# A change to a kernel

A Trainium2 kernel in Tile for eight cores. Each change is traced through the code before it is run; then its result is given, and at the end why.

## The reference

~~~python
import jax, jax.numpy as jnp
from jax import lax
import numpy as np
D_MODEL = 1024
BATCH = 1
SEQ = 2048
DEPTH = 2
CHUNK = 64
PLE_DIM = 256
N_A = DEPTH // 2
N_B = DEPTH - N_A
POOL_WINDOWS = (2, 4, 8, 16)
N_POOL_GROUPS = len(POOL_WINDOWS)
POOL_GROUP_DIM = D_MODEL // N_POOL_GROUPS
POOL_WMAX = max(POOL_WINDOWS)
SB_HEADS = 16
SB_HEAD_DIM = D_MODEL // SB_HEADS
SB_SCALE = SB_HEAD_DIM ** -0.5
Q_BLOCK = 128
EPS = 1e-6
kernel_name = "yoco_pool_stickbreaking_hybrid"
def rms_norm(x, g):
    xf = x.astype(jnp.float32)
    y = xf * lax.rsqrt(jnp.mean(xf * xf, axis=-1, keepdims=True) + EPS)
    return (y * g.astype(jnp.float32)).astype(x.dtype)
def pool_mixer(h, w_in, w_group, scale, w_out):
    B, S, _ = h.shape
    u, z = jnp.split(h @ w_in, 2, axis=-1)
    u = u.reshape(B, S, N_POOL_GROUPS, POOL_GROUP_DIM)
    uf = u.astype(jnp.float32)
    cs = jnp.cumsum(uf, axis=1)
    cs_ext = jnp.pad(cs, ((0, 0), (POOL_WMAX, 0), (0, 0), (0, 0)))
    pos1 = jnp.arange(1, S + 1)
    means = []
    for g, w in enumerate(POOL_WINDOWS):
        lo = cs_ext[:, POOL_WMAX - w: POOL_WMAX - w + S, g]
        cnt = jnp.minimum(pos1, w).astype(jnp.float32)[None, :, None]
        means.append((cs[:, :, g] - lo) / cnt)
    pooled = (jnp.stack(means, axis=2) - uf).astype(h.dtype)
    mixed = jnp.einsum('bsgc,gcd->bsgd', pooled, w_group).reshape(B, S, D_MODEL) * scale
    return (mixed * jax.nn.silu(z)) @ w_out
def split_heads(t):
    B, S, _ = t.shape
    return t.reshape(B, S, SB_HEADS, SB_HEAD_DIM).transpose(0, 2, 1, 3)
def stick_breaking_attention(q, k, v):
    S = q.shape[2]
    outs = []
    for blk in range(S // Q_BLOCK):
        t0 = blk * Q_BLOCK
        L = t0 + Q_BLOCK
        logits = jnp.einsum('bhtd,bhsd->bhts', q[:, :, t0:L], k[:, :, :L]).astype(jnp.float32) * SB_SCALE
        t_idx = t0 + jnp.arange(Q_BLOCK)[:, None]
        s_idx = jnp.arange(L)[None, :]
        mask = s_idx < t_idx
        log_keep = jnp.where(mask, jax.nn.log_sigmoid(-logits), 0.0)
        later = lax.cumsum(log_keep, axis=log_keep.ndim - 1, reverse=True) - log_keep
        log_a = jax.nn.log_sigmoid(logits) + later
        a = jnp.where(mask, jnp.exp(log_a), 0.0)
        outs.append(jnp.einsum('bhts,bhsd->bhtd', a.astype(v.dtype), v[:, :, :L]))
    return jnp.concatenate(outs, axis=2)
def setup_float32(seed: int = 0) -> dict:
    key = jax.random.key(0)
    ks = jax.random.split(key, 20)
    D, C = D_MODEL, POOL_GROUP_DIM
    f32 = jnp.float32
    def nrm(k, shape, fan_in, gain=1.0):
        return jax.random.normal(k, shape, f32) * (gain * fan_in ** -0.5)
    def gain(k, shape):
        return 1.0 + 0.05 * jax.random.normal(k, shape, f32)
    return {
        "x": jax.random.normal(ks[0], (BATCH, SEQ, D), f32),
        "p": jax.random.normal(ks[1], (DEPTH, BATCH, SEQ, PLE_DIM), f32),
        "a_norm": gain(ks[2], (N_A, D)),
        "a_w_in": nrm(ks[3], (N_A, D, 2 * D), D),
        "a_w_group": nrm(ks[4], (N_A, N_POOL_GROUPS, C, C), C),
        "a_scale": gain(ks[5], (N_A, D)),
        "a_w_out": nrm(ks[6], (N_A, D, D), D, 0.5),
        "kv_norm": gain(ks[7], (D,)),
        "w_kv": nrm(ks[8], (D, 2 * D), D),
        "k_norm": gain(ks[9], (SB_HEAD_DIM,)),
        "b_norm": gain(ks[10], (N_B, D)),
        "b_w_in": nrm(ks[11], (N_B, D, 2 * D), D),
        "b_q_norm": gain(ks[12], (N_B, SB_HEAD_DIM)),
        "b_w_out": nrm(ks[13], (N_B, D, D), D, 0.5),
        "ple_w": nrm(ks[14], (DEPTH, PLE_DIM, D), PLE_DIM, 0.5),
        "ple_gate_w": nrm(ks[15], (DEPTH, D, D), D),
    }
def reference_float32(x, p, a_norm, a_w_in, a_w_group, a_scale, a_w_out, kv_norm, w_kv, k_norm,
              b_norm, b_w_in, b_q_norm, b_w_out, ple_w, ple_gate_w):
    B, S, _ = x.shape
    k_sh = v_sh = None
    for i in range(DEPTH):
        if i < N_A:
            h = rms_norm(x, a_norm[i])
            x = x + pool_mixer(h, a_w_in[i], a_w_group[i], a_scale[i], a_w_out[i])
        else:
            j = i - N_A
            if j == 0:
                kv_in = rms_norm(x, kv_norm)
                k_all, v_all = jnp.split(kv_in @ w_kv, 2, axis=-1)
                k_sh = rms_norm(split_heads(k_all), k_norm)
                v_sh = split_heads(v_all)
            h = rms_norm(x, b_norm[j])
            q, z = jnp.split(h @ b_w_in[j], 2, axis=-1)
            q = rms_norm(split_heads(q), b_q_norm[j])
            o = stick_breaking_attention(q, k_sh, v_sh)
            o = o.transpose(0, 2, 1, 3).reshape(B, S, D_MODEL)
            x = x + (o * jax.nn.silu(z)) @ b_w_out[j]
        x = x + (p[i] @ ple_w[i]) * jax.nn.sigmoid(x @ ple_gate_w[i])
    return x
_drawn_inputs = setup_float32
def setup_float32(seed=0):
    import zlib
    import numpy as np
    out = dict(_drawn_inputs(seed))
    spreads = {}
    factors = {'a_norm': 3.169,
     'a_scale': 4.426,
     'kv_norm': 6.002,
     'k_norm': 8.0,
     'b_norm': 5.954,
     'b_q_norm': 8.0}
    for name, (base, spread) in spreads.items():
        noise = np.random.default_rng([zlib.crc32(name.encode()), seed]).standard_normal(out[name].shape)
        drawn = base * np.exp(spread * noise) if base else spread * noise
        out[name] = __import__('jax').numpy.asarray(drawn.astype(out[name].dtype))
    for name, factor in factors.items():
        out[name] = (out[name] * factor).astype(out[name].dtype)
    return out
def setup_inputs():
    return {k: jnp.asarray(v).astype(jnp.bfloat16) for k, v in setup_float32(0).items()}
def reference(**inputs):
    out = reference_float32(**{k: v.astype(jnp.float32) for k, v in inputs.items()})
    return jax.tree.map(lambda v: v.astype(jnp.bfloat16), out)
~~~

## The kernel

This version passes the check below.

~~~python
import numpy as np
import ml_dtypes
import concourse.bass as bass
import concourse.tile as tile
from concourse import mybir
from contextlib import ExitStack
F32 = mybir.dt.float32
BF16 = mybir.dt.bfloat16
F16 = mybir.dt.float16
I32 = mybir.dt.int32
ACT = mybir.ActivationFunctionType
ALU = mybir.AluOpType
AX = mybir.AxisListType
PSUM = bass.MemoryType.PSUM
D = 1024
KT = 8
EPS = 1e-6
NC = 8
GROUPS = [list(range(8))]
WINDOWS = (2, 4, 8, 16)
def input_shard_spec() -> dict[str, tuple]:
    return {}
def _band_tables():
    t = np.arange(128)[None, :]
    s = np.arange(128)[:, None]
    k = np.arange(16)[:, None]
    th = np.arange(16)[None, :]
    def one(first):
        main = np.zeros((128, 4, 128), np.float32)
        halo = np.zeros((32, 4, 16), np.float32)
        out = np.zeros((128, 704), np.float32)
        for g, w in enumerate(WINDOWS):
            cnt = np.minimum(t + 1, w) if first else np.full_like(t, w)
            main[:, g] = np.where((s <= t) & (s > t - w), 1.0 / cnt, 0.0) - (s == t)
            if not first:
                halo[16:, g] = np.where(k - 16 > th - w, 1.0 / w, 0.0)
        out[:, 0:512] = main.reshape(128, 512)
        out[:, 512:640] = np.eye(128)
        out[:32, 640:704] = halo.reshape(32, 64)
        return out
    return np.concatenate([one(c == 0) for c in range(NC)], axis=0)
def _const_table():
    ident = np.eye(128, dtype=np.float32)
    flip = ident[::-1].copy()
    p = np.arange(128)[:, None]
    c = np.arange(128)[None, :]
    mask = np.where(c <= p, -1e30, 0.0)
    bf = np.concatenate([ident, mask], axis=1).astype(ml_dtypes.bfloat16).view(np.uint16)
    hf = np.concatenate([ident, flip], axis=1).astype(np.float16).view(np.uint16)
    return np.concatenate([bf, hf], axis=1).view(ml_dtypes.bfloat16)
def kernel(tc: tile.TileContext, ins: dict, outs: list) -> None:
    nc = tc.nc
    out = outs[0]
    bands_d = nc.inline_tensor(_band_tables().astype(np.float16), name="bands")
    const_d = nc.inline_tensor(_const_table(), name="consts")
    pid = nc.sync.partition_id()
    outer, stage_a = ExitStack(), ExitStack()
    def pool(es, name, bufs, **kw):
        return es.enter_context(tc.tile_pool(name=name, bufs=bufs, **kw))
    cp = pool(outer, "const", 1)
    kp = pool(outer, "keep", 1)
    sp = pool(outer, "small", 2)
    b1p = pool(outer, "b1", 2)
    bk = pool(outer, "b1keep", 1)
    psB = pool(outer, "psB", 2, space=PSUM)
    wa = pool(stage_a, "wA", 1)
    aa = pool(stage_a, "actA", 1)
    psA = pool(stage_a, "psA", 3, space=PSUM)
    consts = cp.tile([128, 512], BF16, name="consts_sb")
    nc.scalar.dma_start(out=consts[:], in_=const_d[:, :])
    ident, mask = consts[:, 0:128], consts[:, 128:256]
    ident16, flip16 = consts[:, 256:384].bitcast(F16), consts[:, 384:512].bitcast(F16)
    band_sb = [cp.tile([128, 704], F16, name=f"band{h}") for h in range(2)]
    grow = cp.tile([32, 128], BF16, name="grow")
    hrow = cp.tile([2, 128], BF16, name="hrow")
    for n, src in enumerate([ins["a_norm"][0, :], ins["a_scale"][0, :], ins["b_norm"][0, :], ins["kv_norm"][:]]):
        nc.scalar.dma_start(out=grow[8 * n:8 * n + 8, :], in_=src.rearrange("(kt p) -> kt p", p=128))
    x_sb = [aa.tile([128, D], BF16, name=f"x{h}") for h in range(2)]
    xh_sb = [aa.tile([128, D], BF16, name=f"xo{h}", tag=f"sg{h}") for h in range(2)]
    warm = cp.tile([128, 1], F32, name="warm")
    nc.vector.memset(warm[:], 0.0)
    nc.scalar.activation(warm[:], warm[:], ACT.Sigmoid)
    for h in range(2):
        for q in range(1, 4):
            nc.gpsimd.memset(xh_sb[h][32 * q:32 * q + 32, :], 0.0)
    def load_x(h):
        nc.sync.dma_start(out=x_sb[h][:], in_=ins["x"][0, bass.ds(pid * 128 + 1024 * h, 128), :])
        prev = (pid + 15) % 16
        lo = prev * 128 + 96 if h == 0 else pid * 128 + 992
        nc.sync.dma_start(out=xh_sb[h][0:32, :], in_=ins["x"][0, bass.ds(lo, 32), :])
    def load_w(p_, src, cols, name, splits=1, after=None):
        w = p_.tile([128, src.shape[0] // 128, cols], BF16, tag=name, name=name)
        v = src.rearrange("(kt p) n -> p kt n", p=128)
        step = cols // splits
        for s in range(splits):
            ld = nc.sync.dma_start(out=w[:, :, s * step:(s + 1) * step], in_=v[:, :, s * step:(s + 1) * step])
            if after is not None:
                tc.add_manual_dep(ld.ins, after.ins.name,
                                  mybir.DependencyInfo(mybir.DependencyClass.Sync, mybir.DependencyReason.DATA),
                                  reason="load behind the exchange")
        return w
    load_x(0)
    nc.sync.dma_start(out=band_sb[0][:], in_=bands_d[bass.ds(pid * 128, 128), :])
    w_in = wa.tile([128, KT, 2048], BF16, name="w_in")
    w_in_v = ins["a_w_in"][0].rearrange("(kt p) n -> p kt n", p=128)
    for s in range(4):
        nc.sync.dma_start(out=w_in[:, :, s * 512:(s + 1) * 512], in_=w_in_v[:, :, s * 512:(s + 1) * 512])
        if s == 0:
            load_x(1)
            nc.sync.dma_start(out=band_sb[1][:], in_=bands_d[128:256, :])
    w_grp = wa.tile([128, 4, 2, 256], BF16, name="w_grp")
    nc.sync.dma_start(out=w_grp[:], in_=ins["a_w_group"][0].rearrange("g (ct p) d -> p g ct d", p=128))
    w_out = load_w(wa, ins["a_w_out"][0], D, "w_out", 2)
    p_sb = []
    for h in range(2):
        pt = aa.tile([128, 256], BF16, name=f"p0{h}")
        nc.sync.dma_start(out=pt[:], in_=ins["p"][0, 0, bass.ds(pid * 128 + 1024 * h, 128), :])
        p_sb.append(pt)
    for n, src in enumerate([ins["k_norm"].rearrange("(o h p) -> o h p", o=1, h=1),
                             ins["b_q_norm"].rearrange("o (h p) -> o h p", h=1)]):
        nc.sync.dma_start(out=hrow[n:n + 1, :].rearrange("o (h p) -> o h p", h=2), in_=src.to_broadcast([1, 2, 64]))
    ple0 = load_w(wa, ins["ple_w"][0], D, "ple0")
    gate0 = load_w(wa, ins["ple_gate_w"][0], D, "gate0", 2)
    w4r = bk.tile([128, KT, 512], BF16, name="w4r", tag="kv")
    w4 = kp.tile([128, KT, 512], F16, name="w4")
    for n, (src, off) in enumerate([
        (ins["b_w_in"][0], 0), (ins["w_kv"], 0), (ins["w_kv"], 1024), (ins["b_w_in"][0], 1024),
    ]):
        v = src.rearrange("(kt p) n -> p kt n", p=128)
        nc.sync.dma_start(out=w4r[:, :, n * 128:(n + 1) * 128], in_=v[:, :, bass.ds(pid * 128 + off, 128)])
    ple1 = load_w(kp, ins["ple_w"][1], D, "ple1")
    p1_sb = []
    for h in range(2):
        pt = kp.tile([128, 256], BF16, name=f"p1{h}")
        nc.sync.dma_start(out=pt[:], in_=ins["p"][1, 0, bass.ds(pid * 128 + 1024 * h, 128), :])
        p1_sb.append(pt)
    zeros = cp.tile([128, 1], F32, name="zeros")
    nc.gpsimd.memset(zeros[:], 0.0)
    gps0 = psA.tile([128, 1024], BF16, tag="d0", name="gT")
    nc.tensor.transpose(gps0[:, 0:32], grow[:], ident[0:32, 0:32])
    gains = cp.tile([128, 32], F32, name="gains")
    nc.vector.tensor_copy(gains[:], gps0[:, 0:32])
    a_norm, a_scale = gains[:, 0:8], gains[:, 8:16]
    def rsqrt(ss, n, inv, tag):
        v = sp.tile([128, n], F32, name="rs_v", tag=f"{tag}v")
        nc.vector.tensor_scalar(v[:], ss, inv, EPS, op0=ALU.mult, op1=ALU.add)
        y = sp.tile([128, n], I32, name="rs_y", tag=f"{tag}y")
        nc.vector.tensor_scalar(y[:], v[:].bitcast(I32), -0.5, float(0x5F3759DF), op0=ALU.mult, op1=ALU.add)
        yf = y[:].bitcast(F32)
        t = sp.tile([128, n], F32, name="rs_t", tag=f"{tag}t")
        for _ in range(2):
            nc.vector.scalar_tensor_tensor(t[:], yf, -0.5, v[:], op0=ALU.mult, op1=ALU.mult)
            nc.vector.tensor_tensor(t[:], t[:], yf, op=ALU.mult)
            nc.vector.scalar_tensor_tensor(yf, t[:], 1.5, yf, op0=ALU.add, op1=ALU.mult)
        return yf
    def transposes(src, perm, dst_ps, n=KT):
        for kt in range(n):
            nc.tensor.transpose(dst_ps[:, kt * 128:(kt + 1) * 128], src[:, kt * 128:(kt + 1) * 128], perm)
    class Stream:
        def __init__(self, act, ps, sfx):
            self.act, self.ps, self.sfx = act, ps, sfx
            self.n = 0
        def sb(self, shape, dtype, tag, name=None):
            self.n += 1
            return self.act.tile(shape, dtype, tag=f"{tag}{self.sfx}", name=f"{name or tag}{self.sfx}_{self.n}")
        def d(self, dtype=F32):
            self.n += 1
            return self.ps.tile([128, 512 if dtype == F32 else 1024], dtype, tag=f"d{self.sfx}",
                                name=f"d{self.sfx}_{self.n}")
    def gate_stage(S, xa, pt, ple, gate, res):
        xab = S.sb([128, D], BF16, "xab")
        nc.scalar.copy(xab[:], xa[:])
        tps = S.d(BF16)
        transposes(xab, ident, tps)
        xaT = S.sb([128, KT, 128], BF16, "pooT")
        nc.vector.tensor_copy(xaT[:].rearrange("p a b -> p (a b)"), tps[:])
        pps = S.d(BF16)
        transposes(pt, ident, pps, 2)
        pT = S.sb([128, 2, 128], BF16, "pT")
        nc.scalar.copy(pT[:].rearrange("p a b -> p (a b)"), pps[:, 0:256])
        for n in range(2):
            sl = slice(n * 512, (n + 1) * 512)
            gps = S.d()
            for kt in range(KT):
                nc.tensor.matmul(gps[:], lhsT=xaT[:, kt, :], rhs=gate[:, kt, sl], start=kt == 0, stop=kt == KT - 1)
            sg = S.sb([128, 512], F32, "sg")
            nc.scalar.activation(sg[:], gps[:], ACT.Sigmoid)
            lps = S.d()
            for kt in range(2):
                nc.tensor.matmul(lps[:], lhsT=pT[:, kt, :], rhs=ple[:, kt, sl], start=kt == 0, stop=kt == 1)
            nc.vector.tensor_tensor(sg[:], lps[:], sg[:], op=ALU.mult)
            nc.vector.tensor_tensor(res[:, sl], xa[:, sl], sg[:], op=ALU.add)
    def phase_a(h, S):
        stat = cp.tile([128, 2], F32, name=f"statA{h}")
        nc.vector.memset(stat[:], 1.0)
        junk = S.sb([128, D], BF16, "xab")
        junk2 = S.sb([128, D], BF16, "hn")
        nc.vector.tensor_tensor_reduce(junk[:], x_sb[h][:], x_sb[h][:], 1.0, 0.0, ALU.mult, ALU.add, stat[:, 0:1])
        nc.scalar.activation(junk2[0:32, :], xh_sb[h][0:32, :], ACT.Square, accum_out=stat[0:32, 1:2])
        rA = rsqrt(stat[:], 2, 1.0 / D, f"rA{h}")
        bs = S.sb([128, 704], F16, "xs")
        nc.vector.tensor_scalar(bs[:, 0:640], band_sb[h][:, 0:640], rA[:, 0:1], None, op0=ALU.mult)
        nc.vector.tensor_scalar(bs[:, 640:704], band_sb[h][:, 640:704], rA[:, 1:2], None, op0=ALU.mult)
        hpT = S.sb([128, KT, 512], F16, "hpT")
        for kt in range(KT):
            ps = S.d()
            nc.tensor.matmul(ps[:], lhsT=x_sb[h][:, kt * 128:(kt + 1) * 128], rhs=bs[:, 0:512],
                             start=True, stop=False, skip_group_check=True)
            nc.tensor.matmul(ps[:].rearrange("p (g t) -> p g t", g=4)[:, :, 0:16],
                             lhsT=xh_sb[h][:, kt * 128:(kt + 1) * 128],
                             rhs=bs[:, 640:704].rearrange("p (g t) -> p g t", g=4),
                             start=False, stop=True, skip_group_check=True)
            if kt % 2:
                nc.scalar.activation(hpT[:, kt, :], ps[:], ACT.Copy, scale=a_norm[:, kt:kt + 1])
            else:
                nc.vector.tensor_scalar(hpT[:, kt, :], ps[:], a_norm[:, kt:kt + 1], None, op0=ALU.mult)
        hT = S.sb([128, KT, 128], F16, "hT")
        for q in range(2):
            tps = S.d()
            for kt in range(4 * q, 4 * q + 4):
                nc.tensor.matmul(tps[:, (kt % 4) * 128:(kt % 4) * 128 + 128], lhsT=x_sb[h][:, kt * 128:(kt + 1) * 128],
                                 rhs=bs[:, 512:640], start=True, stop=True)
            nc.vector.tensor_tensor(hT[:, 4 * q:4 * q + 4, :], tps[:].rearrange("p (a b) -> p a b", a=4),
                                    a_norm[:, 4 * q:4 * q + 4].unsqueeze(2).to_broadcast([128, 4, 128]), op=ALU.mult)
        pooT = S.sb([128, KT, 128], F16, "pooT")
        for half in range(2):
            ps = S.d()
            for c in range(4):
                ct = half * 4 + c
                for kt in range(KT):
                    nc.tensor.matmul(ps[:, c * 128:(c + 1) * 128], lhsT=w_in[:, kt, ct * 128:(ct + 1) * 128],
                                     rhs=hpT[:, kt, (ct // 2) * 128:(ct // 2 + 1) * 128],
                                     start=kt == 0, stop=kt == KT - 1)
            nc.scalar.copy(pooT[:, half * 4:half * 4 + 4, :].rearrange("p a b -> p (a b)"), ps[:])
        zs = S.sb([128, KT, 128], F16, "zs")
        for half in range(2):
            ps = S.d()
            for c in range(4):
                ct = half * 4 + c
                for kt in range(KT):
                    nc.tensor.matmul(ps[:, c * 128:(c + 1) * 128],
                                     lhsT=w_in[:, kt, 1024 + ct * 128:1024 + (ct + 1) * 128],
                                     rhs=hT[:, kt, :], start=kt == 0, stop=kt == KT - 1)
            zsl = zs[:, half * 4:half * 4 + 4, :]
            nc.scalar.activation(zsl.rearrange("p a b -> p (a b)"), ps[:], ACT.Sigmoid)
            for c in range(4):
                ct = half * 4 + c
                nc.vector.scalar_tensor_tensor(zs[:, ct, :], ps[:, c * 128:(c + 1) * 128],
                                               a_scale[:, ct:ct + 1], zs[:, ct, :], op0=ALU.mult, op1=ALU.mult)
        yT = S.sb([128, KT, 128], F16, "hT")
        for half in range(2):
            ps = S.d()
            for c in range(4):
                dt_ = half * 4 + c
                g, dd = dt_ // 2, dt_ % 2
                for ct in range(2):
                    nc.tensor.matmul(ps[:, c * 128:(c + 1) * 128], lhsT=w_grp[:, g, ct, dd * 128:(dd + 1) * 128],
                                     rhs=pooT[:, 2 * g + ct, :], start=ct == 0, stop=ct == 1)
            nc.vector.tensor_tensor(yT[:, half * 4:half * 4 + 4, :].rearrange("p a b -> p (a b)"), ps[:],
                                    zs[:, half * 4:half * 4 + 4, :].rearrange("p a b -> p (a b)"), op=ALU.mult)
        xa = S.sb([128, D], F32, "xa")
        for n in range(2):
            ps = S.d()
            for kt in range(KT):
                nc.tensor.matmul(ps[:], lhsT=yT[:, kt, :], rhs=w_out[:, kt, n * 512:(n + 1) * 512],
                                 start=kt == 0, stop=kt == KT - 1)
            nc.vector.tensor_tensor(xa[:, n * 512:(n + 1) * 512], ps[:], x_sb[h][:, n * 512:(n + 1) * 512], op=ALU.add)
        x1 = kp.tile([128, D], F32, name=f"x1{h}")
        gate_stage(S, xa, p_sb[h], ple0, gate0, x1)
        return x1
    def phase_a_tail(h, S, x1):
        st = sp.tile([128, 1], F32, name=f"st{h}", tag=f"st{h}")
        junk = S.sb([128, D], BF16, "xab")
        nc.scalar.activation(junk[:], x1[:], ACT.Square, accum_out=st[:])
        r1 = rsqrt(st[:], 1, 1.0 / D, f"r1{h}")
        xn = S.sb([128, D], F16, "hn")
        nc.vector.tensor_scalar(xn[:], x1[:], r1[:, 0:1], None, op0=ALU.mult)
        tps = S.d(F16)
        transposes(xn, flip16, tps)
        xs = kp.tile([128, D], F16, name=f"xs{h}")
        nc.scalar.copy(xs[:], tps[:])
        return xs
    def exchange(dst, src, pattern, kind):
        with tc.collective(replica_groups=GROUPS, shared_outs=[dst], sems=1) as cc:
            (recv,) = cc.sems
            inc = cc.remote_dma_broadcast_einops(dst, src, remote_sem=recv, **{kind: pattern})
            cc.wait_inc(recv, inc, acquire=[dst], expected_ns=6500)
    for n in range(4):
        for kt in range(KT):
            gi = 16 if n in (0, 3) else 24
            nc.gpsimd.tensor_scalar(w4[:, kt, n * 128:(n + 1) * 128], w4r[:, kt, n * 128:(n + 1) * 128],
                                    gains[:, gi + kt:gi + kt + 1], 1.0, op0=ALU.mult, op1=ALU.mult)
    kv = bk.tile([128, 2, 16, 128], F16, name="kv", tag="kv")
    kT, vv = kv[:, 0], kv[:, 1]
    qp = bk.tile([128, 16, 2, 128], F16, name="qp")
    zz = bk.tile([128, 16, 128], F16, name="zz")
    qkn = [bk.tile([128, 2, 3, 128], F16, name=f"qkn{n}") for n in range(2)]
    for n in range(2):
        nc.gpsimd.memset(qkn[n][:], 0.0)
    xall = [kp.tile([128, 8, D], F16, name="xall0", tag="xall0"), None]
    x1s = [None, None]
    def b1_project(g):
        h = g // 4
        raw = b1p.tile([128, 2, 256], F32, name=f"raw{g}", tag="raw")
        sq = b1p.tile([128, 2, 256], F32, name=f"sq{g}", tag="sq")
        for a in range(2):
            i = 2 * g + a
            slot = 15 - i
            ps = psB.tile([128, 512], F32, tag="d", name=f"b{g}{a}")
            for kt in range(KT):
                mm = nc.tensor.matmul(ps[:], lhsT=xall[h][:, i % 8, kt * 128:(kt + 1) * 128], rhs=w4[:, kt, :],
                                 start=kt == 0, stop=kt == KT - 1)
            nc.scalar.copy(raw[:, a, :], ps[:, 0:256])
            nc.scalar.activation(sq[:, a, :], ps[:, 0:256], ACT.Square)
            nc.scalar.copy(vv[:, slot, :], ps[:, 256:384])
            sgz = b1p.tile([128, 128], F32, name=f"sgz{i}", tag="sgz")
            nc.scalar.activation(sgz[:], ps[:, 384:512], ACT.Sigmoid)
            nc.vector.tensor_tensor(zz[:, slot, :], ps[:, 384:512], sgz[:], op=ALU.mult)
        ssum = sp.tile([128, 8], F32, name=f"ssum{g}", tag="ssum")
        nc.vector.tensor_reduce(ssum[:], sq[:].rearrange("p a (g d) -> p (a g) d", d=64), axis=AX.X, op=ALU.add)
        rr = rsqrt(ssum[:], 8, 1.0 / 64, "rq").rearrange("p (a g) -> p a g", a=2)
        qk = qkn[g % 2]
        for a in range(2):
            flat = qk[:, a].rearrange("p b c -> p (b c)")
            eng = nc.vector if g < 2 else nc.gpsimd
            eng.tensor_tensor(
                flat.rearrange("p (g d) -> p g d", d=64)[:, 0:4:3, :],
                raw[:, a, 0:128].rearrange("p (g d) -> p g d", d=64),
                rr[:, a, 0:2].unsqueeze(2).to_broadcast([128, 2, 64]), op=ALU.mult)
            eng.tensor_tensor(
                qk[:, a, 2, :].rearrange("p (g d) -> p g d", d=64),
                raw[:, a, 128:256].rearrange("p (g d) -> p g d", d=64),
                rr[:, a, 2:4].unsqueeze(2).to_broadcast([128, 2, 64]), op=ALU.mult)
        return mm
    def b1_transpose(g):
        tps = psB.tile([128, 1024], F16, tag="d", name=f"bt{g}")
        for a in range(2):
            for w in range(3):
                nc.tensor.transpose(tps[:, (a * 4 + w) * 128:(a * 4 + w + 1) * 128], qkn[g % 2][:, a, w, :], ident16)
        t4 = tps[:].rearrange("p (a w t) -> p a w t", a=2, w=4)
        s1 = 15 - 2 * g - 1
        for a in range(2):
            nc.vector.tensor_copy(qp[:, s1 + 1 - a], t4[:, a, 0:2, :])
            last = nc.scalar.activation(kT[:, s1 + 1 - a, :], t4[:, a, 2, :], ACT.Copy, scale=gqk[:])
        return last
    S0, S1 = Stream(aa, psA, "0"), Stream(aa, psA, "1")
    x1s[0] = phase_a(0, S0)
    xs0 = phase_a_tail(0, S0, x1s[0])
    hps = psB.tile([128, 1024], BF16, tag="d", name="hT_")
    nc.tensor.transpose(hps[:, 0:2], hrow[:], ident[0:2, 0:2])
    hg = cp.tile([128, 2], F32, name="hg")
    nc.vector.tensor_copy(hg[:], hps[:, 0:2])
    gqk = cp.tile([128, 1], F32, name="gqk")
    nc.vector.tensor_tensor(gqk[:], hg[:, 0:1], hg[:, 1:2], op=ALU.mult)
    exchange(xall[0][:], xs0[:], "R p f -> S p R f", "repeat")
    x1s[1] = phase_a(1, S1)
    with tc.issue_after(b1_project(0).ins):
        xs1 = phase_a_tail(1, S1, x1s[1])
    stage_a.close()
    rt = dict(reuse_waits="tile")
    bp = pool(outer, "B", 1, **rt)
    pP = pool(outer, "attP", 3, **rt)
    pa = pool(outer, "att", 3, **rt)
    fp = pool(outer, "fin", 1, **rt)
    psT = pool(outer, "psT", 2, space=PSUM, **rt)
    psO = pool(outer, "psO", 1, space=PSUM, **rt)
    psL = pool(outer, "psL", 3, space=PSUM, **rt)
    xall[1] = bp.tile([128, 8, D], F16, name="xall1", tag="xall1")
    exchange(xall[1][:], xs1[:], "R p f -> S p R f", "repeat")
    ysends = [bp.tile([128, 8, 128], F16, name=f"ys{h}") for h in range(2)]
    yrecvs = [bp.tile([128, 8, 128], F16, name=f"yr{h}") for h in range(2)]
    subs = {}
    def attention_tile(i):
        slot_i = 15 - i
        nblk = i + 1
        ops = psO.tile([128, 128], F32, tag="o", name=f"o{i}")
        for hd in range(2):
            P = pP.tile([128, 2049], F32, name=f"P{i}{hd}", tag="P")
            nc.gpsimd.memset(P[:, 0:1], 1.0)
            done = 0
            nch = -(-nblk // 8)
            while done < nblk:
                n = -(-(nblk - done) // nch)
                nch -= 1
                W = n * 128
                c0 = done * 128
                npc = -(-n // 4)
                b0 = 0
                while b0 < n:
                    nb = -(-(n - b0) // npc)
                    npc -= 1
                    w = nb * 128
                    l = psL.tile([128, 512], F32, tag="l", name="l")
                    sl = slot_i + done + b0
                    diag = done + b0 == 0
                    nc.tensor.matmul(l[:, 0:w], lhsT=qp[:, slot_i, hd, :],
                                     rhs=kT[:, sl:sl + nb, :].rearrange("p a b -> p (a b)"),
                                     start=True, stop=not diag, skip_group_check=True)
                    if diag:
                        nc.tensor.matmul(l[:, 0:128], lhsT=ident, rhs=mask, start=False, stop=True,
                                         skip_group_check=True)
                    nc.scalar.activation(l[:, 0:w], l[:, 0:w], ACT.Sigmoid, scale=-0.125)
                    p0 = c0 + b0 * 128
                    nc.vector.tensor_tensor_scan(P[:, p0 + 1:p0 + w + 1], l[:, 0:w], zeros[:].to_broadcast([128, w]),
                                                 1.0 if diag else P[:, p0:p0 + 1], op0=ALU.mult, op1=ALU.add)
                    b0 += nb
                a = pa.tile([128, 1024], F16, name=f"a{i}{hd}{done}", tag="a")
                subs[i] = nc.gpsimd.tensor_tensor(a[:, 0:W], P[:, c0:c0 + W], P[:, c0 + 1:c0 + W + 1],
                                                  op=ALU.subtract)
                tps = psT.tile([128, 1024], F16, tag="t", name="t")
                for b in range(n):
                    nc.tensor.transpose(tps[:, b * 128:(b + 1) * 128], a[:, b * 128:(b + 1) * 128], ident16)
                aT = pa.tile([128, 1024], F16, name=f"aT{i}{hd}{done}", tag="aT")
                nc.scalar.copy(aT[:, 0:W], tps[:, 0:W])
                for b in range(n):
                    nc.tensor.matmul(ops[:, hd * 64:hd * 64 + 64], lhsT=aT[:, b * 128:(b + 1) * 128],
                                     rhs=vv[:, slot_i + done + b, hd * 64:hd * 64 + 64],
                                     start=done + b == 0, stop=done + b == nblk - 1, skip_group_check=True)
                done += n
        yrow = pa.tile([128, 128], F16, name=f"yrow{i}", tag="yrow")
        nc.vector.tensor_tensor(yrow[:], ops[:], zz[:, slot_i, :], op=ALU.mult)
        tps = psT.tile([128, 1024], F16, tag="t", name="ty")
        nc.tensor.transpose(tps[:, 0:128], yrow[:], flip16)
        nc.vector.tensor_copy(ysends[i // 8][:, i % 8, :], tps[:, 0:128])
    def final(h):
        S = Stream(fp, psB, "")
        xb = S.sb([128, D], F32, "xa")
        for n in range(2):
            ps = S.d()
            for kt in range(KT):
                nc.tensor.matmul(ps[:], lhsT=yrecvs[h][:, kt, :], rhs=b_out[:, kt, n * 512:(n + 1) * 512],
                                 start=kt == 0, stop=kt == KT - 1)
            nc.vector.tensor_tensor(xb[:, n * 512:(n + 1) * 512], ps[:], x1s[h][:, n * 512:(n + 1) * 512], op=ALU.add)
        res = S.sb([128, D], BF16, f"res{h}")
        gate_stage(S, xb, p1_sb[h], ple1, gate1, res)
        every = (kp, bp)[h].tile([128, 8, D], BF16, name=f"every{h}", tag=f"xall{h}")
        exchange(every[:], res[:], "R p f -> S p R f", "repeat")
        nc.sync.dma_start(out=out[0, h * 1024:(h + 1) * 1024, :].rearrange("(r p) f -> p r f", p=128), in_=every[:])
    for g in range(3):
        if g:
            b1_project(g)
        if g:
            last = b1_transpose(g - 1)
    b_out = load_w(bp, ins["b_w_out"][0], D, "b_out", after=last)
    gate1 = load_w(bp, ins["ple_gate_w"][1], D, "gate1", after=last)
    for g in range(8):
        attention_tile(2 * g)
        if g + 3 < 8:
            b1_project(g + 3)
        attention_tile(2 * g + 1)
        if g + 2 < 8:
            b1_transpose(g + 2)
        if g == 3:
            tc.hold_ready_signals(GROUPS, subs[5].ins)
            exchange(yrecvs[0][:], ysends[0][:], "R p S f -> S p R f", "rearrange")
        if g == 6:
            tc.hold_ready_signals(GROUPS, subs[10].ins)
            final(0)
    exchange(yrecvs[1][:], ysends[1][:], "R p S f -> S p R f", "rearrange")
    final(1)
    outer.close()
~~~

## The check

Each version is built for the chip and then run in the instruction-level simulator with its race detector on. The run must end, and the outputs must be finite and agree with the reference within bounds. A version can fail by a data race, a semaphore race, a deadlock, NaN or inf, wrong values, a read of memory that it has not written, or a refusal by the build. The simulator fills memory that was never written with NaN and refuses most reads of bytes that still belong to an earlier tile. Tile gives a tile its slot at its first write; tiles of one tag take their slots in the order in which the code first writes them, while other ready work may be reordered; a deadlock over slots is found when the kernel is built. The race detector takes semaphore waits and drains, with what follows from them, as order. Queue order serves between TensorE's matmuls and transposes, except in the row-tile case below; on another engine it does not order a compute instruction's write after an earlier compute instruction's read, whatever the distance. It also counts as data races, when nothing orders them, two engines on one PSUM bank and 32-partition quadrant, reads included; two matmuls from different row tiles of one tiling mode into one bank and quadrant; and two Pool instructions in which different Q7 cores both read or both write the same 16 partitions, the cores being counted from each operand's start partition. A wait on an engine's compute instruction covers its earlier compute instructions. Most reads of SBUF or PSUM bytes last written under another tensor's name are refused, padding included.

## Change 1, to the kernel above

~~~diff
--- before.py
+++ after.py
@@ -167,13 +167,16 @@
             self.n += 1
             return self.ps.tile([128, 512 if dtype == F32 else 1024], dtype, tag=f"d{self.sfx}",
                                 name=f"d{self.sfx}_{self.n}")
-    def gate_stage(S, xa, pt, ple, gate, res):
+    def gate_stage(S, xa, pt, ple, gate, res, ev=None, add=None):
         xab = S.sb([128, D], BF16, "xab")
         nc.scalar.copy(xab[:], xa[:])
         tps = S.d(BF16)
         transposes(xab, ident, tps)
         xaT = S.sb([128, KT, 128], BF16, "pooT")
-        nc.vector.tensor_copy(xaT[:].rearrange("p a b -> p (a b)"), tps[:])
+        if ev is None:
+            nc.vector.tensor_copy(xaT[:].rearrange("p a b -> p (a b)"), tps[:])
+        else:
+            nc.scalar.copy(xaT[:].rearrange("p a b -> p (a b)"), tps[:])
         pps = S.d(BF16)
         transposes(pt, ident, pps, 2)
         pT = S.sb([128, 2, 128], BF16, "pT")
@@ -189,7 +192,7 @@
             for kt in range(2):
                 nc.tensor.matmul(lps[:], lhsT=pT[:, kt, :], rhs=ple[:, kt, sl], start=kt == 0, stop=kt == 1)
             nc.vector.tensor_tensor(sg[:], lps[:], sg[:], op=ALU.mult)
-            nc.vector.tensor_tensor(res[:, sl], xa[:, sl], sg[:], op=ALU.add)
+            (add or nc.vector).tensor_tensor(res[:, sl], xa[:, sl], sg[:], op=ALU.add)
     def phase_a(h, S):
         stat = cp.tile([128, 2], F32, name=f"statA{h}")
         nc.vector.memset(stat[:], 1.0)
@@ -340,7 +343,7 @@
         t4 = tps[:].rearrange("p (a w t) -> p a w t", a=2, w=4)
         s1 = 15 - 2 * g - 1
         for a in range(2):
-            nc.vector.tensor_copy(qp[:, s1 + 1 - a], t4[:, a, 0:2, :])
+            nc.scalar.copy(qp[:, s1 + 1 - a], t4[:, a, 0:2, :])
             last = nc.scalar.activation(kT[:, s1 + 1 - a, :], t4[:, a, 2, :], ACT.Copy, scale=gqk[:])
         return last
     S0, S1 = Stream(aa, psA, "0"), Stream(aa, psA, "1")
@@ -359,8 +362,8 @@
     stage_a.close()
     rt = dict(reuse_waits="tile")
     bp = pool(outer, "B", 1, **rt)
-    pP = pool(outer, "attP", 3, **rt)
-    pa = pool(outer, "att", 3, **rt)
+    pP = pool(outer, "attP", 4, **rt)
+    pa = pool(outer, "att", 4, **rt)
     fp = pool(outer, "fin", 1, **rt)
     psT = pool(outer, "psT", 2, space=PSUM, **rt)
     psO = pool(outer, "psO", 1, space=PSUM, **rt)
@@ -370,42 +373,45 @@
     ysends = [bp.tile([128, 8, 128], F16, name=f"ys{h}") for h in range(2)]
     yrecvs = [bp.tile([128, 8, 128], F16, name=f"yr{h}") for h in range(2)]
     subs = {}
+    def split(n, most):
+        k = -(-n // most)
+        return [n // k + (1 if x < n % k else 0) for x in range(k)]
     def attention_tile(i):
         slot_i = 15 - i
         nblk = i + 1
         ops = psO.tile([128, 128], F32, tag="o", name=f"o{i}")
+        P = []
         for hd in range(2):
-            P = pP.tile([128, 2049], F32, name=f"P{i}{hd}", tag="P")
-            nc.gpsimd.memset(P[:, 0:1], 1.0)
-            done = 0
-            nch = -(-nblk // 8)
-            while done < nblk:
-                n = -(-(nblk - done) // nch)
-                nch -= 1
-                W = n * 128
-                c0 = done * 128
-                npc = -(-n // 4)
-                b0 = 0
-                while b0 < n:
-                    nb = -(-(n - b0) // npc)
-                    npc -= 1
-                    w = nb * 128
+            P.append(pP.tile([128, 2049], F32, name=f"P{i}{hd}", tag="P"))
+            nc.gpsimd.memset(P[hd][:, 0:1], 1.0)
+        done = 0
+        for n in split(nblk, 8):
+            W = n * 128
+            c0 = done * 128
+            b0 = done
+            for nb in split(n, 4):
+                w = nb * 128
+                p0 = b0 * 128
+                sl = slot_i + b0
+                ls = []
+                for hd in range(2):
                     l = psL.tile([128, 512], F32, tag="l", name="l")
-                    sl = slot_i + done + b0
-                    diag = done + b0 == 0
                     nc.tensor.matmul(l[:, 0:w], lhsT=qp[:, slot_i, hd, :],
                                      rhs=kT[:, sl:sl + nb, :].rearrange("p a b -> p (a b)"),
-                                     start=True, stop=not diag, skip_group_check=True)
-                    if diag:
+                                     start=True, stop=b0 > 0, skip_group_check=True)
+                    if b0 == 0:
                         nc.tensor.matmul(l[:, 0:128], lhsT=ident, rhs=mask, start=False, stop=True,
                                          skip_group_check=True)
                     nc.scalar.activation(l[:, 0:w], l[:, 0:w], ACT.Sigmoid, scale=-0.125)
-                    p0 = c0 + b0 * 128
-                    nc.vector.tensor_tensor_scan(P[:, p0 + 1:p0 + w + 1], l[:, 0:w], zeros[:].to_broadcast([128, w]),
-                                                 1.0 if diag else P[:, p0:p0 + 1], op0=ALU.mult, op1=ALU.add)
-                    b0 += nb
+                    ls.append(l)
+                for hd in range(2):
+                    nc.vector.tensor_tensor_scan(P[hd][:, p0 + 1:p0 + w + 1], ls[hd][:, 0:w],
+                                                 zeros[:].to_broadcast([128, w]),
+                                                 1.0 if b0 == 0 else P[hd][:, p0:p0 + 1], op0=ALU.mult, op1=ALU.add)
+                b0 += nb
+            for hd in range(2):
                 a = pa.tile([128, 1024], F16, name=f"a{i}{hd}{done}", tag="a")
-                subs[i] = nc.gpsimd.tensor_tensor(a[:, 0:W], P[:, c0:c0 + W], P[:, c0 + 1:c0 + W + 1],
+                subs[i] = nc.gpsimd.tensor_tensor(a[:, 0:W], P[hd][:, c0:c0 + W], P[hd][:, c0 + 1:c0 + W + 1],
                                                   op=ALU.subtract)
                 tps = psT.tile([128, 1024], F16, tag="t", name="t")
                 for b in range(n):
@@ -413,10 +419,17 @@
                 aT = pa.tile([128, 1024], F16, name=f"aT{i}{hd}{done}", tag="aT")
                 nc.scalar.copy(aT[:, 0:W], tps[:, 0:W])
                 for b in range(n):
-                    nc.tensor.matmul(ops[:, hd * 64:hd * 64 + 64], lhsT=aT[:, b * 128:(b + 1) * 128],
-                                     rhs=vv[:, slot_i + done + b, hd * 64:hd * 64 + 64],
-                                     start=done + b == 0, stop=done + b == nblk - 1, skip_group_check=True)
-                done += n
+                    mm = nc.tensor.matmul(ops[:, hd * 64:hd * 64 + 64], lhsT=aT[:, b * 128:(b + 1) * 128],
+                                          rhs=vv[:, slot_i + done + b, hd * 64:hd * 64 + 64],
+                                          start=hd + done + b == 0, stop=done + b == nblk - 1, skip_group_check=True)
+                    if hd + done + b == 0:
+                        first = mm
+                    elif done + b == 0:
+                        tc.add_manual_dep(mm.ins, first.ins.name,
+                                          mybir.DependencyInfo(mybir.DependencyClass.NoSync,
+                                                               mybir.DependencyReason.DATA),
+                                          reason="the first matmul clears the bank's written bits")
+            done += n
         yrow = pa.tile([128, 128], F16, name=f"yrow{i}", tag="yrow")
         nc.vector.tensor_tensor(yrow[:], ops[:], zz[:, slot_i, :], op=ALU.mult)
         tps = psT.tile([128, 1024], F16, tag="t", name="ty")
@@ -432,7 +445,7 @@
                                  start=kt == 0, stop=kt == KT - 1)
             nc.vector.tensor_tensor(xb[:, n * 512:(n + 1) * 512], ps[:], x1s[h][:, n * 512:(n + 1) * 512], op=ALU.add)
         res = S.sb([128, D], BF16, f"res{h}")
-        gate_stage(S, xb, p1_sb[h], ple1, gate1, res)
+        gate_stage(S, xb, p1_sb[h], ple1, gate1, res, *((nc.scalar, nc.gpsimd) if h == 0 else ()))
         every = (kp, bp)[h].tile([128, 8, D], BF16, name=f"every{h}", tag=f"xall{h}")
         exchange(every[:], res[:], "R p f -> S p R f", "repeat")
         nc.sync.dma_start(out=out[0, h * 1024:(h + 1) * 1024, :].rearrange("(r p) f -> p r f", p=128), in_=every[:])
~~~

### Trace

1. Hunks in order.
- `gate_stage` gains `ev`, `add`; with `ev` set, `xaT` (tag `pooT`) is evacuated by `nc.scalar.copy` from a `d` bank instead of VectorE.
- The final add into `res[:, sl]` goes to `add or nc.vector`.
- `b1_transpose`: `qp[:, s1 + 1 - a]` is filled by ScalarE from a psB bank.
- `attP`, `att` go from 3 to 4 buffers (SBUF tags `P`, `a`, `aT`, `yrow`).
- `split` replaces the inline chunk arithmetic; both heads run together per chunk over `P[0]`, `P[1]`, two `l` tiles, two `a`/`t`/`aT`; the `ops` start flag changes and a manual NoSync edge is added.
- `final(0)` passes `(nc.scalar, nc.gpsimd)`.

2. Space after `stage_a.close()`, in bytes per partition.
- const: 1024+2816+256+256, plus 128 for gains and six small 32-byte tiles, 4672.
- keep: w4 8192, ple1 4096, p1 1024, x1 8192, xs 4096, xall0 16384, together 41984.
- small: 15 rsqrt tags, st0, st1 and ssum, 18×32×2=1152.
- b1: (2048+2048+512)×2=9216. b1keep: 8192+8192+4096+3072=23552.
- B: 16384+8192+16384+16384=57344.
- attP: 8196 padded to 8224, ×4=32896. att: (2048+2048+256)×4=17408.
- fin: 4096+2048+2048+512+2048+2048+2048=14848.
- Total 203072. The Trainium skill's SBUF page gives about 208 KiB usable; about 9,800 remain. PSUM remains 2+2+1+3=8 banks. The pools fit.

3. Does `split` give the old sizes? nblk=1: k=1, [1]. nblk=9, most=8: k=2, [5,4]; old: ceil(9/2)=5, then 4. n=5, most=4: [3,2]; old ceil(5/2)=3, 2. nblk=16: [8,8], each [4,4]. Widths stay at most 512 fp32, one bank.

4. Indices. `b0 = done` now counts absolutely. For i=8 (slot_i=7), chunk 1: done=5, b0=5, nb=4, sl=12, covering kT slots 12..15; p0=640, scan writes P columns 641..1152. The seed is `P[hd][:, p0:p0+1]`, column 640, written by the preceding scan ending at 3*128+256=640. The subtract reads 640..1151 and 641..1152. For i=0: sl=15, columns 1..128. For i=15: the last piece has b0=12, writes 1537..2048, inside 2049. Column 0 is written by the gpsimd memset under the same tile before the first subtract. The masked matmul still occurs only for `b0 == 0`, on columns 0:128 of the `start=True` matmul. All written before read.

5. Can three `l` slots jam? For one piece: l0 matmul and sigmoid, l1 matmul and sigmoid, scan0, scan1. Two slots are held at once; the next piece takes the third, then l0's slot after scan0. Scan0 needs l0, P and the constant `zeros`, never a later `l`. No cycle. ScalarE on l1 while VectorE scans l0 touches different banks.

6. Slots of P. Each attention tile first-writes two `P` tiles by gpsimd memsets. Tile i+2's memset waits for tile i's last subtract and for the scans, all earlier in code and on gpsimd earlier in the queue. The four `a`/`aT` slots free after the transposes or `ops` matmuls, which need `t` (two slots, each freed by the `aT` copy, or for `ty` by VectorE's copy into `ysends`). The `ty` transpose comes after both heads' `aT` copies. Every release precedes its waiter in code order.

7. Written bits in `ops`: two groups now lie open in one bank. For i=8 the order is hd0 b=0..4, hd1 b=0..4, hd0 b=0..3 with done=5, then hd1. `start=hd + done + b == 0` is true once. The Trainium skill's PSUM page says the flag clears the whole 2 KiB bank over the written quadrants; lhsT has 128 columns, so all four quadrants are cleared. Head 1's first matmul has the flag off, finds columns 64:128 clear and overwrites; this is the page's first idiom, with disjoint columns. Setting is per quadrant and column, so hd0's columns 0:64 do not mark 64:128. Later chunks add.

8. Could head 1's first matmul be moved ahead of `first`? It writes other columns, but in the same bank of the same tile, where Tile gives two TensorE instructions queue order. `tc.add_manual_dep(mm.ins, first.ins.name, ...)` has the argument order used in `load_w`, dependent first, and states the same order. NoSync suffices because matmuls complete in program order on TensorE. Later hd1 matmuls write the same columns as hd1's first one and follow it. `first` is assigned in the hd=0, done=0, b=0 trip before the `elif` can occur. The previous tile's `yrow` read is waited for at the slot's first write, which is `first`; head 1 comes behind it on the queue.

9. Does head 1's unflagged write count as reading o{i-1}'s bytes? With the bit clear the matmul overwrites rather than adds, and the simulator follows the bits, so no old value enters.

10. `nc.scalar.copy(qp[...], t4[:, a, 0:2, :])`: [128,2,128] F16 from PSUM to F16 SBUF; ScalarE may read any dtype there. The neighbouring `kT` activation is on the same engine, so the bank now has one reader engine. `last` is still the `kT` activation.

11. `final(0)`: the gpsimd add takes `xa` F32 and `sg` F32 in SBUF into `res` BF16 in SBUF; no PSUM operand. All operands start at partition 0, so each Q7 core keeps its own 16 partitions. `sg` has one buffer: n=1's sigmoid waits for n=0's gpsimd add, a tracked release. The broadcast reading `res` depends on that write, and Tile supplies the wait. With `ev` set, `xaT` is written by `nc.scalar.copy` before the gate matmuls, in the same shape.

12. Could the gpsimd add block the exchange across cores? It waits on gate matmuls, hence on `yrecvs[0]`, whose exchange was traced at g==3 and needs tiles 0..7 only. Its ready signals are held behind `subs[5]`, and final(0)'s behind `subs[10]`; both are earlier gpsimd subtracts (with the heads merged, `subs[i]` is still the tile's last). All cores run one schedule, so the earlier exchange needs nothing queued after the add. The bodies of the collective helpers are not printed; the printed lines show no cycle.

13. Weighing: no fault follows. The riskiest new access is head 1's unflagged first matmul into the shared `ops` bank, closed by the single start flag and the queue order behind `first`, which the manual edge repeats. The residual risk is unseen gpsimd ordering around the collective. The forecast is a pass.

Verdict before the run: it passes the check (chance of passing: 83 in 100).

### Result

The version passed the check.

## Why change 1 passed

A near version gave wrong values:

~~~text
AssertionError: relative error 3.407066e-01 > 2e-2
assert 0.3407065534590717 < 0.02
~~~

From that version to this one:

~~~diff
--- before.py
+++ after.py
@@ -364,5 +364,5 @@
     bp = pool(outer, "B", 1, **rt)
     pP = pool(outer, "attP", 4, **rt)
-    pa = pool(outer, "att", 3, **rt)
+    pa = pool(outer, "att", 4, **rt)
     fp = pool(outer, "fin", 1, **rt)
     psT = pool(outer, "psT", 2, space=PSUM, **rt)
@@ -420,7 +420,14 @@
                 nc.scalar.copy(aT[:, 0:W], tps[:, 0:W])
                 for b in range(n):
-                    nc.tensor.matmul(ops[:, hd * 64:hd * 64 + 64], lhsT=aT[:, b * 128:(b + 1) * 128],
-                                     rhs=vv[:, slot_i + done + b, hd * 64:hd * 64 + 64],
-                                     start=done + b == 0, stop=done + b == nblk - 1, skip_group_check=True)
+                    mm = nc.tensor.matmul(ops[:, hd * 64:hd * 64 + 64], lhsT=aT[:, b * 128:(b + 1) * 128],
+                                          rhs=vv[:, slot_i + done + b, hd * 64:hd * 64 + 64],
+                                          start=hd + done + b == 0, stop=done + b == nblk - 1, skip_group_check=True)
+                    if hd + done + b == 0:
+                        first = mm
+                    elif done + b == 0:
+                        tc.add_manual_dep(mm.ins, first.ins.name,
+                                          mybir.DependencyInfo(mybir.DependencyClass.NoSync,
+                                                               mybir.DependencyReason.DATA),
+                                          reason="the first matmul clears the bank's written bits")
             done += n
         yrow = pa.tile([128, 128], F16, name=f"yrow{i}", tag="yrow")
~~~

The riskiest place is the `ops` bank. Both heads now advance chunk by chunk, so two accumulation groups lie open in one 2 KiB bank over the same four quadrants. The Trainium skill's PSUM page decides it: a matmul that starts a group clears the written bits, not the data, of the whole bank on those quadrants, and a matmul without that flag then overwrites.

The near version kept `start=done + b == 0`, true once per head. For tiles 8 to 15 `split(nblk, 8)` gives two chunks. At i=8 ([5, 4]) head 0 sums b=0..4 into columns 0:64, head 1's first matmul clears their bits, and head 0's next matmul with done=5 overwrites. Five of nine blocks are lost, finite and silent, as `relative error 3.407066e-01 > 2e-2` fits; the message names no tile. Tiles 0 to 7 have one chunk, so in code order head 0 is complete before that clear.

`start=hd + done + b == 0` sets the flag once per tile. Head 1's first matmul finds columns 64:128 clear and overwrites; it stays behind that clear in TensorE's queue, since both write one bank of one tile, and `tc.add_manual_dep(mm.ins, first.ins.name, ...)` states the same order. The kernel before the change finished head 0's loop before head 1 started. No run is shown with the single start flag but without the manual edge; the near version lacked both. The repair also takes `att` from 3 to 4 buffers, which changes the number of slots and not the values; the kernel before the change passed with 3.

On a chip. No chip run of this version is shown, and a pass in the simulator leaves that open.

The trace in hindsight. The forecast was right. Step 7 decided it, running i=8 with its chunks of five and four and finding one flag per tile; step 8 found head 1's first matmul ordered behind it. The byte total in step 2 recounts to 203072, leaving about 9,800 of about 212,800. Step 12 rested partly on collective helpers whose bodies are not printed; the pass settles that doubt for this schedule in the simulator, as it does the slot order of steps 5 and 6.

To carry over. When a loop change interleaves accumulation groups that share a PSUM bank and quadrant, check that only the first matmul there carries the start flag, that the groups use disjoint columns, and that the other groups' first matmuls are ordered behind it.
